# A change to a kernel

A Trainium2 kernel in raw Bass. Each change is traced through the code before it is run; then its result is given, and at the end why.

## The inputs

From the reference program:

~~~python
D_MODEL = 1024
BATCH = 1
SEQ = 256
DEPTH = 1
CHUNK = 64
HG_HEADS = 8
HG_DK = 64
HG_DV = 64
HG_WIDTH = HG_HEADS * HG_DK
CONV_WIDTH = 512
CONV_K = 3
N_BRANCH = 2
PEER_HEADS = 8
PEER_NKEYS = 128
PEER_N = PEER_NKEYS * PEER_NKEYS
PEER_QDIM = 256
PEER_HALF = PEER_QDIM // 2
PEER_TOPK = 16
PEER_BLOCK = 128
EPS = 1e-6
IN_SPLITS = [HG_WIDTH] * 4 + [CONV_WIDTH] * 3 + [N_BRANCH * D_MODEL]
IN_COLS = sum(IN_SPLITS)
DEPTH_2 = 2
HEAD_DIM = 64
SB_HEADS = 8
SB_WIDTH = SB_HEADS * HEAD_DIM
POOL_WINDOWS = (2, 4, 8, 16)
POOL_WIDTH = D_MODEL // 2
POOL_GROUP = POOL_WIDTH // len(POOL_WINDOWS)
EVEN_IN = 3 * SB_WIDTH + POOL_WIDTH
EVEN_MIX = SB_WIDTH + POOL_WIDTH
MOBA_HEADS = D_MODEL // HEAD_DIM
MOBA_WIDTH = MOBA_HEADS * HEAD_DIM
MOBA_BLOCK = 256
MOBA_TOPK = 3
MOBA_QCHUNK = 16
Q_BLOCK = 128
D_FF = 2816
N_EVEN = (DEPTH_2 + 1) // 2
N_ODD = DEPTH_2 // 2
RMS_EPS = 1e-6
_drawn_inputs = setup_inputs
def setup_inputs(seed=0):
    out = dict(first_inputs(seed))
    for name, value in second_inputs(seed + 1).items():
        if name != "x":
            out[name + "_2"] = value
    return out
def setup_inputs(seed=0):
    import zlib
    import numpy as np
    out = dict(_drawn_inputs(seed))
    spreads = {}
    factors = {'hg_lb_logits': 3.942, 'hg_out_norm_g': 3.575, 'norm_ffn_g': 2.842}
    for name, (base, spread) in spreads.items():
        noise = np.random.default_rng([zlib.crc32(name.encode()), seed]).standard_normal(out[name].shape)
        drawn = base * np.exp(spread * noise) if base else spread * noise
        out[name] = __import__('jax').numpy.asarray(drawn.astype(out[name].dtype))
    for name, factor in factors.items():
        out[name] = (out[name] * factor).astype(out[name].dtype)
    return out
~~~

## The kernel

This version passes the check below. Parts that the changes do not touch are left out, as marked.

~~~python
from contextlib import ExitStack
import numpy as np
import concourse.bass as bass
from concourse import mybir
from concourse.alu_op_type import AluOpType as ALU
STOP = None
ACT = mybir.ActivationFunctionType
AX_X = mybir.AxisListType.X
F32 = mybir.dt.float32
F32R = mybir.dt.float32r
U32 = mybir.dt.uint32
P = 128
T = 256
D = 1024
KT = D // P
TT = T // P
HEADS = 8
DH = 64
CHUNK = 64
NKEYS = 128
TOPK = 16
PEER_GROUPS = 16
D_FF = 2816
FT = D_FF // P
ODD_HEADS = 16
WINDOWS = (2, 4, 8, 16)
PAD = 16
# ... lines 28 to 30 left out
SCALE = DH ** -0.5
# ... lines 32 to 38 left out
GAINS = ["norm_mix_g", "norm_ffn_g", "norm_final_g", "norm_ffn1_0", "norm_mix_0", "norm_ffn2_0",
         "norm_ffn1_1", "norm_mix_1", "norm_ffn2_1", "norm_final"]
COL = {name: KT * i for i, name in enumerate(GAINS)}
# ... lines 42 to 74 left out
RAW, W_HI, W_LO = 0, RING * D, 2 * RING * D
# ... lines 76 to 87 stand in the diff
    first, at = {}, 0
    for name, n in STREAM[:end]:
        first[name] = at
# ... lines 91 to 94 left out
def tile_readers(first):
    order = []
    order += ["act"] * 20 + ["dve"] * 8 + ["act"] * 16
    order += ["dve"] * 8 + ["dve"] * 8
# ... lines 99 to 107 stand in the diff
    readers = tile_readers(first)
    tile_at = {}
# ... lines 110 to 115 left out
    def slab_of(name, i):
        return first[name] + i
    def tile_buf(j, half=0):
        return tile[:, 2 * (j % 2) + half, :]
    def reads(engine, j):
        return sum(r == engine for r in readers[:j + 1])
    with ExitStack() as ctx:
        def sb(name, at, shape, dt=F32):
            return nc.alloc_sbuf_tensor_at(name, [P] + shape, dt, offset=BASE + 4 * at)
        def sem(name):
            return ctx.enter_context(nc.semaphore(name))
        raw = sb("raw", RAW, [RING, D])
        w_hi = sb("w_hi", W_HI, [RING, D], F32R)
# ... lines 129 to 142 stand in the diff
        idx2_T = sb("idx2_T", MID + 8 * P + T, [T])
# ... lines 144 to 146 left out
        h32 = sb("h32", ARENA + 2560, [KT, T])
        sq = sb("sq", ARENA + 4608, [KT, T])
        A = ARENA + 6656
        mixc = sb("mixc", ARENA, [N_MIXC])
        ident = mixc[:, 0:P]
# ... lines 152 to 159 left out
        vv = sb("vv", A + 5120, [TT, 512])
# ... lines 161 to 167 left out
        S = sb("S", A + 19520, [4, 4, P])
# ... lines 169 to 172 left out
        X = sb("X", ARENA + 2560, [2, 4, T])
# ... lines 174 to 182 left out
        best = sb("best", A + 8320, [TT, HEADS, TOPK])
# ... lines 184 to 189 left out
        gts = sb("gts", A + 12416, [TT, HEADS, TOPK])
        gsum = sb("gsum", A + 12672, [TT, HEADS, 2])
        attc = sb("attc", ARENA, [N_ATTC])
        ident2 = attc[:, 0:P]
# ... lines 194 to 199 left out
        aq = sb("aq", A, [4, T])
        ak = sb("ak", A + 1024, [4, T])
        av = sb("av", A + 2048, [TT, 512])
        pu = sb("pu", A + 3072, [4, PAD + T])
# ... lines 204 to 208 left out
        bq = sb("bq", A, [KT, T])
        bk = sb("bk", A + 2048, [KT, T])
        bv = sb("bv", A + 4096, [TT, D])
# ... lines 212 to 214 left out
        acc = ctx.enter_context(nc.psum_tensor("acc", [P, KT, T], F32))
        front = ctx.enter_context(nc.psum_tensor("front", [P, 2, 2 * T], F32))
        tile = ctx.enter_context(nc.psum_tensor("tile", [P, 4, T], F32))
        banks = acc[:, :, :].rearrange("p (b a) t -> p b (a t)", b=4)
        fronts = front[:, :, :]
# ... lines 220 to 222 left out
        slab_used = sem("slab_used")
        pool_done = sem("pool_products_done")
        tile_read = {"act": sem("tile_read_by_act"), "dve": sem("tile_read_by_dve")}
        small_in = sem("small_inputs_landed")
        keys_in_sem = sem("keys_landed")
# ... lines 228 to 237 stand in the diff
        gate_ready = sem("gate_ready")
        hid_ready = sem("hid_ready")
# ... lines 240 to 257 left out
        y_lo_ready = sem("y_lo_ready")
# ... lines 259 to 263 left out
        gate_diff = sem("gate_diff")
# ... lines 265 to 281 left out
        u_ready = sem("pool_u_ready")
# ... lines 283 to 290 left out
        block = ctx.enter_context(nc.Block())
        def layer_stages():
            for name, stage in (("ffn0", ("ffn", 0)), ("even_in", ("even", 0)), ("ffn1", ("ffn", 1)),
                                ("ffn2", ("ffn", 2)), ("qkv", ("odd", 0)), ("ffn3", ("ffn", 3))):
# ... lines 295 to 300 stand in the diff
            sp.dma_start(cols[:, :], cols_in).then_inc(small_in, 16)
            sp.dma_start(lane[:, :, :], ones_in).then_inc(small_in, 16)
            for s in range(RING):
                sp.dma_start(raw[:, s, :], stream[s, :, :]).then_inc(landed[s], 16)
            sp.dma_start(mixc[:, :], mixc_in).then_inc(small_in, 16)
            with sp.Fori(1, NSLAB // RING) as turn:
                for s in range(RING):
                    sp.wait_ge(lo_ready, turn * RING + (s + 1 - RING))
                    sp.dma_start(raw[:, s, :], stream[bass.ds(turn * RING + s, 1), :, :]
                                 .rearrange("a p n -> (a p) n")).then_inc(landed[s], 16)
# ... lines 311 to 319 stand in the diff
            def link(ins):
                ins.then_inc(act_own, 1)
                own[0] += 1
                act.wait_ge(act_own, own[0])
            def split_hi(n, turn=None, per=0):
# ... lines 325 to 328 left out
                if turn is None:
                    act.wait_ge(landed[s], 16 * loads)
                    if n >= RING:
                        act.wait_ge(slab_used, n + 1 - RING)
                else:
# ... lines 334 to 362 stand in the diff
                    S0 = done + s
                    k = s % 2
# ... lines 365 to 373 stand in the diff
                step(0, n0)
                n = n0 + fronts_
                turns = 4 if fronts_ == 2 else 2
                loops = (steps - 1) // turns
                with act.Fori(0, loops) as turn:
                    for c in range(turns):
                        step(1 + c, n + c * per_step, turn, turns)
                        split_hi(n + c * per_step + fronts_ + RING, turn, turns * per_step)
                for s in range(1 + loops * turns, steps):
                    m = n + (s - 1) * per_step
# ... lines 384 to 393 stand in the diff
            for i in range(44):
                if i < 4:
                    take("w_in", i, kk[:, i, :], ACT.Sigmoid)
# ... lines 397 to 403 stand in the diff
                    take("w_in", i, cc[:, i - 16, :])
# ... lines 405 to 428 left out
            for m in range(8):
# ... lines 430 to 432 left out
                nc.scalar.copy(h_hi[:, m, :], h32[:, m, :]).then_inc(merged_hi, 1)
            n = first["w_out"]
            for m in range(8):
# ... lines 436 to 445 stand in the diff
                    split_hi(n + i + RING)
                act.wait_ge(gate_diff, 1)
                nc.scalar.activation(gts[:, :, :, :], gts[:, :, :, :], ACT.Exp).then_inc(gate_exp, 1)
# ... lines 449 to 452 left out
                with act.Fori(0, T // 16) as turn:
                    for b in range(4):
                        act.wait_ge(pick_used, turn * 16 + 4 * b + 4)
                        src = (fronts[:, b, :] if b < 2
                               else tile[:, 2 * b - 4:2 * b - 2, :].rearrange("p a t -> p (a t)"))
                        nc.scalar.copy(G[:, bass.ds(turn * 16 + 4 * b, 4), :],
# ... lines 459 to 495 stand in the diff
                                             scale=SCALE).then_inc(z_read, 1)
# ... lines 497 to 516 left out
                    for m in range(8):
                        act.wait_ge(slab_used, n + m + 1)
                        split_hi(n + m + RING)
# ... lines 520 to 532 stand in the diff
                        nc.scalar.copy(y_hi[:, 4 * half:4 * half + 4, :],
                                       y32[:, 4 * half:4 * half + 4, :]).then_inc(y_hi_ready, 1)
# ... lines 535 to 554 left out
                    for m in range(8):
# ... lines 556 to 562 stand in the diff
            def link(ins):
                ins.then_inc(dve_own, 1)
                own[0] += 1
                dve.wait_ge(dve_own, own[0])
            def split_lo(n, turn=None, per=0):
# ... lines 568 to 570 left out
                dve.wait_ge(hi_ready, n + 1 if turn is None else turn * per + (n + 1))
                nc.vector.tensor_tensor(w_lo[:, s, :], raw[:, s, :], w_hi[:, s, :].bitcast(F32),
# ... lines 573 to 597 stand in the diff
                                        ALU.subtract).then_inc(y_lo_ready, 1)
            def mlp(n0, steps, fronts_, done):
                per_step = fronts_ + 1
                def step(s, n, turn=None, turns=0):
                    S0 = done + s
                    k = s % 2
# ... lines 604 to 618 stand in the diff
                    nc.vector.tensor_tensor(mid_lo[:, k, :], hid[:, k, :], mid_hi[:, k, :].bitcast(F32),
                                            ALU.subtract).then_inc(mid_lo_ready, 1)
                step(0, n0)
                n = n0 + fronts_
                turns = 4 if fronts_ == 2 else 2
                loops = (steps - 1) // turns
                with dve.Fori(0, loops) as turn:
                    for c in range(turns):
                        step(1 + c, n + c * per_step, turn, turns)
                        split_lo(n + c * per_step + fronts_ + RING, turn, turns * per_step)
                for s in range(1 + loops * turns, steps):
                    m = n + (s - 1) * per_step
                    step(s, m)
                    split_lo(m + fronts_ + RING)
                split_lo(n0 + steps * per_step - 1 + RING)
# ... lines 634 to 641 left out
            nc.vector.tensor_tensor(lbw[:, 1, :], cols[:, COL["lb0"]:COL["lb0"] + 4], lbw[:, 0, :],
                                    ALU.subtract)
# ... lines 644 to 657 stand in the diff
            link(nc.vector.tensor_tensor(lbw[:, 6, :], lbw[:, 3, :], lbw[:, 5, :], ALU.mult))
            link(nc.vector.tensor_scalar(lbw[:, 7, :], lbw[:, 6, :], -1.0, 1.0, ALU.mult, ALU.add))
            n = first["w_in"]
            j0 = tile_at["w_in"]
# ... lines 662 to 776 left out
            for m in range(8):
# ... lines 778 to 787 left out
                nc.vector.tensor_tensor(h_lo[:, m, :], h32[:, m, :], h_hi[:, m, :].bitcast(F32),
                                        ALU.subtract).then_inc(merged_lo, 1)
            n = first["w_out"]
# ... lines 791 to 803 stand in the diff
                    for tt in range(TT):
# ... lines 805 to 812 left out
                    nc.vector.tensor_copy(top_f[:, :, i, :], top_i[:, :, i, :]).then_inc(keys_read, 1)
# ... lines 814 to 819 stand in the diff
                for tt in range(TT):
                    for h in range(HEADS):
# ... lines 822 to 829 left out
                        link(nc.vector.max_index(ix[:, 0:8], v[:, 0:8], cf))
# ... lines 831 to 839 stand in the diff
# ... lines 840 to 874 left out
# ... lines 875 to 892 stand in the diff
                    dve.wait_ge(slab_used, first[f"ffn{i}"] + 3 * FT)
# ... lines 894 to 912 stand in the diff
                            dve.wait_ge(pooled_ready, g)
                        for r in range(g + 1):
                            to = win[:, r % 2, :]
# ... lines 916 to 950 left out
                    n = first["even_out"]
# ... lines 952 to 963 stand in the diff
# ... lines 964 to 986 left out
                    n = first["w_o"]
# ... lines 988 to 999 stand in the diff
                return nc.tensor.matmul(out, lhsT, rhs, start=start, stop=stop, **kw)
            def wait_slab(n, turn=None, per=0):
                pe.wait_ge(lo_ready, n + 1 if turn is None else turn * per + (n + 1))
# ... lines 1003 to 1007 left out
            def free_tile(j):
# ... lines 1009 to 1019 stand in the diff
            def project_tokens(name, i, n, hi, lo):
                j = tile_at[name] + i
                free_tile(j)
                wait_slab(n)
                s = n % RING
                for tt in range(TT):
                    o = tile_buf(j)[:, tt * P:(tt + 1) * P]
                    for k in range(KT):
                        a, b = hi[:, k, tt * P:(tt + 1) * P], lo[:, k, tt * P:(tt + 1) * P]
                        c = slice(k * P, (k + 1) * P)
                        mm(o, a, w_hi[:, s, c], k == 0, False)
                        mm(o, b, w_hi[:, s, c], False, False)
# ... lines 1032 to 1042 stand in the diff
                        pe.wait_ge(sm, v)
                    else:
                        pe.wait_ge(sm, turn * turns + v)
# ... lines 1046 to 1055 stand in the diff
                def drain(s, n, turn=None, turns=0):
                    S0 = done + s
# ... lines 1058 to 1063 left out
                    ins.then_inc(slab_used, 1)
                feed(0, n0)
# ... lines 1066 to 1071 stand in the diff
                with pe.Fori(0, loops) as turn:
# ... lines 1073 to 1075 left out
                for s in range(2 + loops * turns, steps):
                    m = n + (s - 2) * per_step
# ... lines 1078 to 1085 stand in the diff
            def head(ap, h, tt):
# ... lines 1087 to 1139 left out
            n = first["w_out"]
# ... lines 1141 to 1156 stand in the diff
                        ins = mm(fronts[:, i % 2, tt * P:(tt + 1) * P], qT[:, i, tt * P:(tt + 1) * P],
# ... lines 1158 to 1164 stand in the diff
                pe.wait_ge(picks_ready, 1)
                for i in range(3):
                    for tt in range(TT):
                        src = gts[:, tt, :, :] if i == 2 else idx[:, i, tt, :, :]
# ... lines 1169 to 1188 left out
                mlp(first["peer"], NKEYS, 1, 0, True)
# ... lines 1190 to 1212 stand in the diff
                        k_ = ak[p:p + DH, h // 2, :]
# ... lines 1214 to 1238 left out
                    for m in range(8):
                        project("even_out", m, n + m, y_hi, y_lo)
# ... lines 1241 to 1247 stand in the diff
                            p = DH * (h % 2)
# ... lines 1249 to 1274 left out
                    for m in range(8):
# ... lines 1276 to 1282 stand in the diff
def slabs(inputs):
    w_in = inputs["w_in"][0]
    order = [512, 0, 1024, 1536, 2560, 3072, 2048]
# ... lines 1286 to 1288 left out
    parts.append(tiles(inputs["w_out"][0]))
# ... lines 1290 to 1308 left out
def kernel(**inputs):
# ... lines 1310 to 1332 left out
    for name in arrays:
        arrays[name] = np.ascontiguousarray(arrays[name])
        args.append(nc.dram_tensor(name, arrays[name].shape, F32, kind="ExternalInput").ap())
    args.append(nc.dram_tensor("out_t", (P, KT, T), F32, kind="ExternalOutput").ap())
# ... lines 1337 to 1340 left out
~~~

## The check

Each version is built for the chip and then run in the instruction-level simulator with its race detector on. The run must end, and the outputs must be finite and agree with the reference within bounds. A version can fail by a data race, a semaphore race, a deadlock, NaN or inf, wrong values, a read of memory that it has not written, or a refusal by the build. The simulator fills memory that was never written with NaN and refuses most reads of bytes that still belong to an earlier tile.

## Change 1, to the kernel above

~~~diff
--- before.py
+++ after.py
@@ -76,12 +76,14 @@
 H_HI = 3 * RING * D
 H_LO = H_HI + KT * T
 MID = H_LO + KT * T
-COLS = MID + 4 * 2 * T
+COLS = MID + 5 * 2 * T
 ONES = COLS + P
 RSTD = ONES + 2 * P
-ARENA = RSTD + T
+R_COL = RSTD + T
+ARENA = R_COL + 8
 X_AT = ARENA + P * T - KT * T
 assert (BASE + 4 * (ARENA + P * T)) <= 229344
+N_NORMS = {None: 10, "mix": 1, "peer": 3, "ffn0": 4, "even": 5, "ffn1": 6, "ffn2": 7, "odd": 8}[STOP]
 def stream_plan():
     names = [n for n, _ in STREAM]
     end = names.index(ENDS[STOP or "all"]) + 1
@@ -99,9 +101,9 @@
     if "wquery" in first:
         order += ["act"] * 16
     if "even_in" in first:
-        order += ["act"] * 16 + ["dve"] * 4 + ["dve"] * 8
+        order += ["dve"] * 8 + ["act"] * 4 + ["dve"] * 4 + ["dve"] * 4 + ["dve"] * 8
     if "qkv" in first:
-        order += ["act"] * 24 + ["dve"] * 8
+        order += ["dve"] * 16 + ["act"] * 8 + ["dve"] * 8
     return order
 def build(nc, stream, x_in, cols_in, ones_in, keys_in, wpool_in, mixc_in, attc_in, out):
     first, NSLAB = stream_plan()
@@ -129,14 +131,15 @@
         w_lo = sb("w_lo", W_LO, [RING, D], F32R)
         h_hi = sb("h_hi", H_HI, [KT, T], F32R)
         h_lo = sb("h_lo", H_LO, [KT, T], F32R)
-        gate = sb("gate", MID, [2, T])
-        hid = sb("hid", MID + 2 * T, [2, T])
-        mid_hi = sb("mid_hi", MID + 4 * T, [2, T], F32R)
-        mid_lo = sb("mid_lo", MID + 6 * T, [2, T], F32R)
+        scaled = sb("scaled", MID, [2, 2 * T])
+        hid = sb("hid", MID + 4 * T, [2, T])
+        mid_hi = sb("mid_hi", MID + 6 * T, [2, T], F32R)
+        mid_lo = sb("mid_lo", MID + 8 * T, [2, T], F32R)
         cols = sb("cols", COLS, [N_COLS])
         lane = sb("lane", ONES, [2, P])
         ones, iota = lane[:, 0, :], lane[:, 1, :]
         rstd = sb("rstd", RSTD, [T])
+        r_col = sb("r_col", R_COL, [TT])
         pick1 = sb("pick1", MID, [4, P])
         pick2 = sb("pick2", MID + 4 * P, [4, P])
         idx1_T = sb("idx1_T", MID + 8 * P, [T])
@@ -228,10 +231,16 @@
         attc_sem = sem("attention_constants_landed")
         dve_own = sem("dve_own_steps")
         act_own = sem("act_own_steps")
-        x_ready = sem("x_ready")
+        x_ready = sem("x_pairs_ready")
+        result_ready = sem("result_ready")
         squares = sem("norm_squares")
         sums = sem("norm_sums")
+        sq_summed = sem("norm_squares_added")
         roots = sem("norm_roots")
+        rstd_ready = sem("rstd_ready")
+        r_turned = sem("rstd_turned")
+        r_col_ready = sem("rstd_columns_ready")
+        scaled_ready = sem("front_scaled")
         h32_ready = sem("norm_h32")
         nh_hi = sem("norm_h_hi")
         nh_lo = sem("norm_h_lo")
@@ -295,6 +304,28 @@
                 if name in first:
                     yield stage
         FFN_GAIN = ["norm_ffn1_0", "norm_ffn2_0", "norm_ffn1_1", "norm_ffn2_1"]
+        def stage_gain(kind, i):
+            return FFN_GAIN[i] if kind == "ffn" else {"even": "norm_mix_0", "odd": "norm_mix_1"}[kind]
+        sources = [None, "w_out", 0]
+        x_pairs = 4
+        for kind, i in layer_stages():
+            sources.append({"ffn": x_pairs, "even": x_pairs, "odd": x_pairs}[kind]
+                           if (kind, i) not in (("ffn", 1), ("ffn", 3))
+                           else {1: "even_out", 3: "w_o"}[i])
+            if kind == "ffn":
+                x_pairs += 4
+        sources.append(x_pairs if STOP in (None, "ffn0", "ffn1", "ffn2") else None)
+        def wait_x(eng, q, k):
+            src = sources[q]
+            if isinstance(src, str):
+                eng.wait_ge(tile_read["dve"], reads("dve", tile_at[src] + k))
+            else:
+                eng.wait_ge(x_ready, src + k // 2 + 1)
+        SUM_AT = {"mlp": tile[:, 0, :], "project": front[:, 0, 0:T]}
+        sum_at = [SUM_AT["project"]] * 2 + [SUM_AT["project"]]
+        for kind, i in layer_stages():
+            sum_at.append(SUM_AT["mlp" if kind == "ffn" else "project"])
+        sum_at.append(SUM_AT["mlp"])
         @block.sync
         def _(sp):
             sp.dma_start(x[:, :, :], x_in).then_inc(small_in, 16)
@@ -311,9 +342,18 @@
             for n in range(NSLAB // RING * RING, NSLAB):
                 sp.wait_ge(lo_ready, n + 1 - RING)
                 sp.dma_start(raw[:, n % RING, :], stream[n, :, :]).then_inc(landed[n % RING], 16)
-            sp.wait_ge(x_ready, X_FINAL)
+            sp.wait_ge(result_ready, 1)
             sp.dma_start(out, (h32 if STOP is None else x)[:, :, :]).then_inc(out_done, 16)
             sp.wait_ge(out_done, 16)
+        @block.gpsimd
+        def _(pool):
+            for q in range(1, N_NORMS):
+                for k in range(0, KT, 2):
+                    wait_x(pool, q, k + 1)
+                    if k == 0:
+                        pool.wait_ge(sums, q)
+                    nc.gpsimd.tensor_tensor(sq[:, k:k + 2, :], x[:, k:k + 2, :], x[:, k:k + 2, :], ALU.mult)\
+                        .then_inc(squares, 1)
         @block.scalar
         def _(act):
             own = [0]
@@ -334,29 +374,27 @@
                     act.wait_ge(landed[s], turn * (16 * per // RING) + 16 * loads)
                     act.wait_ge(slab_used, turn * per + (n + 1 - RING))
                 nc.scalar.copy(w_hi[:, s, :], raw[:, s, :]).then_inc(hi_ready, 1)
-            def norm(q, x_count):
-                if q == 0:
-                    act.wait_ge(small_in, 64)
-                else:
-                    act.wait_ge(x_ready, x_count)
-                nc.scalar.activation(sq[:, :, :], x[:, :, :], ACT.Square).then_inc(squares, 1)
+            def root(q):
                 act.wait_ge(sums, q + 1)
-                nc.scalar.activation(rstd[:, :], front[:, 0, 0:T], ACT.Sqrt, scale=1.0 / D,
+                nc.scalar.activation(rstd[:, :], sum_at[q], ACT.Sqrt, scale=1.0 / D,
                                      bias=cols[:, COL["eps"]:COL["eps"] + 1]).then_inc(roots, 1)
-            def norm_hi(i):
-                for half in range(2):
-                    act.wait_ge(h32_ready, 2 * i + half + 1)
-                    nc.scalar.copy(h_hi[:, 4 * half:4 * half + 4, :],
-                                   h32[:, 4 * half:4 * half + 4, :]).then_inc(nh_hi, 1)
+            def operand_hi(q, i, gain):
+                for k in range(KT):
+                    wait_x(act, q, k)
+                    nc.scalar.activation(h_hi[:, k, :], x[:, k, :], ACT.Copy,
+                                         scale=cols[:, COL[gain] + k:COL[gain] + k + 1]).then_inc(nh_hi, 1)
             def take(name, i, out, func=ACT.Copy, scale=1.0):
                 j = tile_at[name] + i
                 act.wait_ge(slab_used, slab_of(name, i) + 1)
                 nc.scalar.activation(out, tile_buf(j), func, scale=scale).then_inc(tile_read["act"], 1)
-            def take_v(name, i, c, v, width):
+            def take_v(name, i, c, v, scaled_=True):
                 j = tile_at[name] + i
                 act.wait_ge(slab_used, slab_of(name, i) + 1)
-                nc.scalar.copy(v[:, :, c * P:(c + 1) * P],
-                               tile_buf(j).rearrange("p (a n) -> p a n", a=TT)).then_inc(tile_read["act"], 1)
+                for tt in range(TT):
+                    ins = nc.scalar.activation(v[:, tt, c * P:(c + 1) * P],
+                                               tile_buf(j)[:, tt * P:(tt + 1) * P], ACT.Copy,
+                                               scale=r_col[:, tt:tt + 1] if scaled_ else 1.0)
+                ins.then_inc(tile_read["act"], 1)
             def mlp(func, n0, steps, fronts_, done):
                 per_step = fronts_ + 1
                 def step(s, n, turn=None, turns=0):
@@ -365,9 +403,8 @@
                     spt, slt = turns, turns * per_step
                     if fronts_ == 2:
                         split_hi(n + RING, turn, slt)
-                    used = n + fronts_
-                    act.wait_ge(slab_used, used if turn is None else turn * slt + used)
-                    nc.scalar.activation(gate[:, k, :], fronts[:, k, 0:T], func).then_inc(gate_ready, 1)
+                    act.wait_ge(scaled_ready, S0 + 1 if turn is None else turn * spt + (S0 + 1))
+                    nc.scalar.activation(scaled[:, k, 0:T], scaled[:, k, 0:T], func).then_inc(gate_ready, 1)
                     split_hi(n + fronts_ - 1 + RING, turn, slt)
                     act.wait_ge(hid_ready, S0 + 1 if turn is None else turn * spt + (S0 + 1))
                     nc.scalar.copy(mid_hi[:, k, :], hid[:, k, :]).then_inc(mid_hi_ready, 1)
@@ -384,10 +421,15 @@
                     step(s, m)
                     split_hi(m + fronts_ + RING)
                 split_hi(n0 + steps * per_step - 1 + RING)
-            norm(0, 0)
+            act.wait_ge(small_in, 64)
+            nc.scalar.activation(sq[:, :, :], x[:, :, :], ACT.Square).then_inc(squares, 1)
+            root(0)
             for n in range(RING):
                 split_hi(n)
-            norm_hi(0)
+            for half in range(2):
+                act.wait_ge(h32_ready, 2 * half + 2)
+                nc.scalar.copy(h_hi[:, 4 * half:4 * half + 4, :],
+                               h32[:, 4 * half:4 * half + 4, :]).then_inc(nh_hi, 4)
             act.wait_ge(lb_diff, 1)
             nc.scalar.activation(lbw[:, 3:5, :], lbw[:, 1:3, :], ACT.Exp).then_inc(lb_exp, 1)
             n = first["w_in"]
@@ -397,7 +439,7 @@
                 elif i < 8:
                     take("w_in", i, qq[:, i - 4, :], ACT.Silu)
                 elif i < 12:
-                    take_v("w_in", i, i - 8, vv, 512)
+                    take_v("w_in", i, i - 8, vv, False)
                 elif i < 16:
                     take("w_in", i, hgs[:, i - 12, :], ACT.Silu)
                 elif i < 20:
@@ -436,10 +478,9 @@
                 act.wait_ge(slab_used, n + m + 1)
                 split_hi(n + m + RING)
             if "peer" in first:
-                norm(1, 1)
-                act.wait_ge(y_lo_ready, 2)
                 nc.scalar.dma_start(keysT[:, :, :], keys_in).then_inc(keys_in_sem, 16)
-                norm_hi(1)
+                operand_hi(1, 1, "norm_ffn_g")
+                root(1)
                 n = first["wquery"]
                 for i in range(16):
                     take("wquery", i, qT[:, i, :])
@@ -459,37 +500,30 @@
                                        src.rearrange("p (t j) -> p t j", t=4)).then_inc(g_copied, 1)
                 act.wait_ge(pick_used, T)
                 mlp(ACT.Gelu, first["peer"], NKEYS, 1, 0)
-                norm(2, 2)
-            stage_norm = 2
+                root(2)
+            q = 3
             done = NKEYS
-            x_count = 3
             attc_loaded = False
             for kind, i in layer_stages():
-                norm(stage_norm + 1, x_count)
+                operand_hi(q, q - 1, stage_gain(kind, i))
+                root(q)
                 if not attc_loaded:
                     attc_loaded = True
                     nc.scalar.dma_start(attc[:, :], attc_in).then_inc(attc_sem, 16)
                     nc.scalar.dma_start(wpool[:, :, :], wpool_in).then_inc(attc_sem, 16)
-                norm_hi(stage_norm)
-                stage_norm += 1
-                x_count += 1
+                q += 1
                 if kind == "ffn":
                     mlp(ACT.Silu, first[f"ffn{i}"], FT, 2, done)
                     done += FT
                 elif kind == "even":
                     n = first["even_in"]
                     for i in range(16):
-                        if i < 4:
-                            take("even_in", i, aq[:, i, :])
-                        elif i < 8:
-                            take("even_in", i, ak[:, i - 4, :])
-                        elif i < 12:
-                            take_v("even_in", i, i - 8, av, 512)
-                        else:
-                            if i == 12:
-                                act.wait_ge(u_ready, 1)
-                            take("even_in", i, pu[:, i - 12, PAD:PAD + T])
+                        act.wait_ge(slab_used, n + i + 1)
                         split_hi(n + i + RING)
+                        if 8 <= i < 12:
+                            if i == 8:
+                                act.wait_ge(r_col_ready, 2)
+                            take_v("even_in", i, i - 8, av)
                     for h in range(HEADS):
                         act.wait_ge(z_done, h + 1)
                         nc.scalar.activation(az[:, h, :], banks[:, h % 4, 0:3 * P], ACT.Copy,
@@ -520,13 +554,12 @@
                 else:
                     n = first["qkv"]
                     for i in range(24):
-                        if i < 8:
-                            take("qkv", i, bq[:, i, :], scale=SCALE)
-                        elif i < 16:
-                            take("qkv", i, bk[:, i - 8, :])
-                        else:
-                            take_v("qkv", i, i - 16, bv, D)
+                        act.wait_ge(slab_used, n + i + 1)
                         split_hi(n + i + RING)
+                        if i >= 16:
+                            if i == 16:
+                                act.wait_ge(r_col_ready, 3)
+                            take_v("qkv", i, i - 16, bv)
                     def take_heads(half):
                         act.wait_ge(bo_done, 8 * half + 8)
                         link(nc.scalar.copy(y32[:, 4 * half:4 * half + 4, :], tile[:, :, :]))
@@ -556,7 +589,7 @@
                         act.wait_ge(slab_used, n + m + 1)
                         split_hi(n + m + RING)
             if STOP is None:
-                norm(stage_norm + 1, x_count)
+                root(q)
         @block.vector
         def _(dve):
             own = [0]
@@ -573,25 +606,41 @@
                                         ALU.subtract).then_inc(lo_ready, 1)
             def col(name, i=0):
                 return cols[:, COL[name] + i:COL[name] + i + 1]
-            def norm_scale(q, gain, to, after=None):
+            def inverse_rms(q):
+                if q:
+                    dve.wait_ge(squares, 1 + 4 * q)
+                    link(nc.vector.tensor_tensor(sq[:, 0:4, :], sq[:, 0:4, :], sq[:, 4:8, :], ALU.add))
+                    link(nc.vector.tensor_tensor(sq[:, 0:2, :], sq[:, 0:2, :], sq[:, 2:4, :], ALU.add))
+                    nc.vector.tensor_tensor(sq[:, 0, :], sq[:, 0, :], sq[:, 1, :], ALU.add)\
+                        .then_inc(sq_summed, 1)
                 dve.wait_ge(roots, q + 1)
-                link(nc.vector.reciprocal(rstd[:, :], rstd[:, :]))
+                nc.vector.reciprocal(rstd[:, :], rstd[:, :]).then_inc(rstd_ready, 1)
+                dve.wait_ge(rstd_ready, q + 1)
+            def operand_lo(q, i, gain):
+                for k in range(KT):
+                    dve.wait_ge(nh_hi, 8 * i + k + 1)
+                    nc.vector.scalar_tensor_tensor(h_lo[:, k, :], x[:, k, :], col(gain, k),
+                                                   h_hi[:, k, :].bitcast(F32), ALU.mult, ALU.subtract)\
+                        .then_inc(nh_lo, 1)
+            def r_columns(count):
+                dve.wait_ge(r_turned, count)
+                nc.vector.tensor_copy(r_col[:, :], front[:, 1, 0:T:P]).then_inc(r_col_ready, 1)
+            def scale_x(gain, to, after=None):
                 for k in range(KT):
                     ins = nc.vector.scalar_tensor_tensor(to[:, k, :], x[:, k, :], col(gain, k), rstd[:, :],
                                                          ALU.mult, ALU.mult)
-                    if after is None:
-                        ins.then_inc(dve_own, 1)
-                        own[0] += 1
-                    elif k % 4 == 3:
+                    if after is not None and k % 2 == 1:
                         ins.then_inc(after, 1)
-            def norm(q, i, gain):
-                norm_scale(q, gain, h32, h32_ready)
-                for half in range(2):
-                    dve.wait_ge(nh_hi, 2 * i + half + 1)
-                    nc.vector.tensor_tensor(h_lo[:, 4 * half:4 * half + 4, :],
-                                            h32[:, 4 * half:4 * half + 4, :],
-                                            h_hi[:, 4 * half:4 * half + 4, :].bitcast(F32),
-                                            ALU.subtract).then_inc(nh_lo, 1)
+                return ins
+            def take(name, i, out, scale=None):
+                j = tile_at[name] + i
+                dve.wait_ge(slab_used, slab_of(name, i) + 1)
+                if scale is None:
+                    ins = nc.vector.tensor_tensor(out, tile_buf(j), rstd[:, :], ALU.mult)
+                else:
+                    ins = nc.vector.scalar_tensor_tensor(out, tile_buf(j), scale, rstd[:, :], ALU.mult,
+                                                         ALU.mult)
+                ins.then_inc(tile_read["dve"], 1)
             def y_low(count, a, b):
                 dve.wait_ge(y_hi_ready, count)
                 nc.vector.tensor_tensor(y_lo[:, a:b, :], y32[:, a:b, :], y_hi[:, a:b, :].bitcast(F32),
@@ -604,15 +653,25 @@
                     spt, slt = turns, turns * per_step
                     def wait(sm, v):
                         dve.wait_ge(sm, v if turn is None else turn * spt + v)
+                    used = n + fronts_
+                    dve.wait_ge(slab_used, used if turn is None else turn * slt + used)
+                    r = rstd[:, :]
                     if fronts_ == 2:
+                        r = r.unsqueeze(1).broadcast_to([P, 2, T])
+                        nc.vector.tensor_tensor(scaled[:, k, :].rearrange("p (a t) -> p a t", a=2),
+                                                fronts[:, k, :].rearrange("p (a t) -> p a t", a=2), r,
+                                                ALU.mult).then_inc(scaled_ready, 1)
                         split_lo(n + RING, turn, slt)
+                    else:
+                        nc.vector.tensor_tensor(scaled[:, k, 0:T], fronts[:, k, 0:T], r, ALU.mult)\
+                            .then_inc(scaled_ready, 1)
                     wait(gate_ready, S0 + 1)
                     if fronts_ == 2:
-                        other = fronts[:, k, T:2 * T]
+                        other = scaled[:, k, T:2 * T]
                     else:
                         other = (G[:, :, s] if turn is None
                                  else G[:, :, bass.ds(turn * turns + s, 1)].rearrange("p t a -> p (t a)"))
-                    nc.vector.tensor_tensor(hid[:, k, :], gate[:, k, :], other, ALU.mult)\
+                    nc.vector.tensor_tensor(hid[:, k, :], scaled[:, k, 0:T], other, ALU.mult)\
                         .then_inc(hid_ready, 1)
                     split_lo(n + fronts_ - 1 + RING, turn, slt)
                     wait(mid_hi_ready, S0 + 1)
@@ -644,14 +703,15 @@
             nc.vector.tensor_tensor(lbw[:, 2, :], cols[:, COL["lb1"]:COL["lb1"] + 4], lbw[:, 0, :],
                                     ALU.subtract).then_inc(lb_diff, 1)
             nc.vector.memset(uu[:, :, 0:2], 0.0)
-            norm_scale(0, "norm_mix_g", h32, h32_ready)
+            inverse_rms(0)
+            scale_x("norm_mix_g", h32, h32_ready)
             for n in range(RING):
                 split_lo(n)
             for half in range(2):
-                dve.wait_ge(nh_hi, half + 1)
+                dve.wait_ge(nh_hi, 4 * half + 4)
                 nc.vector.tensor_tensor(h_lo[:, 4 * half:4 * half + 4, :], h32[:, 4 * half:4 * half + 4, :],
                                         h_hi[:, 4 * half:4 * half + 4, :].bitcast(F32),
-                                        ALU.subtract).then_inc(nh_lo, 1)
+                                        ALU.subtract).then_inc(nh_lo, 4)
             dve.wait_ge(lb_exp, 1)
             link(nc.vector.tensor_tensor(lbw[:, 5, :], lbw[:, 3, :], lbw[:, 4, :], ALU.add))
             link(nc.vector.reciprocal(lbw[:, 5, :], lbw[:, 5, :]))
@@ -791,13 +851,9 @@
             for m in range(8):
                 add_tile("w_out", m)
                 split_lo(n + m + RING)
-            def x_updated():
-                dve.wait_ge(tile_read["dve"], x_reads[0])
-                dve.sem_inc(x_ready, 1)
-            x_reads = [reads("dve", tile_at["w_out"] + 7)]
-            x_updated()
             if "peer" in first:
-                norm(1, 1, "norm_ffn_g")
+                operand_lo(1, 1, "norm_ffn_g")
+                inverse_rms(1)
                 n = first["wquery"]
                 def best_keys(i):
                     dve.wait_ge(keys_done, i + 1)
@@ -814,6 +870,8 @@
                 for i in range(16):
                     dve.wait_ge(slab_used, n + i + 1)
                     split_lo(n + i + RING)
+                    if i == 1:
+                        r_columns(1)
                     if i >= 1:
                         best_keys(i - 1)
                 best_keys(15)
@@ -831,9 +889,13 @@
                         link(nc.vector.match_replace(cf, v[:, 0:8], cf, NEG))
                         link(nc.vector.max(v[:, 8:16], cf))
                         link(nc.vector.max_index(ix[:, 8:16], v[:, 8:16], cf))
-                nc.vector.tensor_tensor(gts[:, :, :, :], best[:, :, :, :],
-                                        best[:, :, :, 0:1].broadcast_to([P, TT, HEADS, TOPK]),
-                                        ALU.subtract).then_inc(gate_diff, 1)
+                link(nc.vector.tensor_tensor(gts[:, :, :, :], best[:, :, :, :],
+                                             best[:, :, :, 0:1].broadcast_to([P, TT, HEADS, TOPK]),
+                                             ALU.subtract))
+                for tt in range(TT):
+                    ins = nc.vector.tensor_scalar(gts[:, tt, :, :], gts[:, tt, :, :], r_col[:, tt:tt + 1],
+                                                  None, ALU.mult)
+                ins.then_inc(gate_diff, 1)
                 link(nc.vector.tensor_scalar(pos1[:, :, :, :], pos[:, :, :, :], 4, None,
                                              ALU.logical_shift_right))
                 link(nc.vector.tensor_scalar(pos2[:, :, :, :], pos[:, :, :, :], 15, None,
@@ -875,18 +937,17 @@
                 dve.wait_ge(pick_used, T)
                 mlp(first["peer"], NKEYS, 1, 0)
                 dve.wait_ge(slab_used, first["peer"] + 2 * NKEYS)
-                ins = nc.vector.tensor_copy(x[:, :, :], acc[:, :, :])
-                ins.then_inc(x_ready, 1)
-                norm_scale(2, "norm_final_g", x)
-                dve.wait_ge(dve_own, own[0])
-                dve.sem_inc(x_ready, 1)
+                for k in range(0, KT, 2):
+                    nc.vector.tensor_copy(x[:, k:k + 2, :], acc[:, k:k + 2, :]).then_inc(x_ready, 1)
+                inverse_rms(2)
+                scale_x("norm_final_g", x, x_ready)
             done = NKEYS
-            i_norm = 2
+            q = 3
             ys = 2
             for kind, i in layer_stages():
-                gain = FFN_GAIN[i] if kind == "ffn" else {"even": "norm_mix_0", "odd": "norm_mix_1"}[kind]
-                norm(i_norm + 1, i_norm, gain)
-                i_norm += 1
+                operand_lo(q, q - 1, stage_gain(kind, i))
+                inverse_rms(q)
+                q += 1
                 if kind == "ffn":
                     mlp(first[f"ffn{i}"], FT, 2, done)
                     done += FT
@@ -894,19 +955,25 @@
                     for b in range(4):
                         ins = nc.vector.scalar_tensor_tensor(x[:, 2 * b:2 * b + 2, :],
                                                              acc[:, 2 * b:2 * b + 2, :], 0.5,
-                                                             x[:, 2 * b:2 * b + 2, :], ALU.mult, ALU.add)
-                    ins.then_inc(x_ready, 1)
+                                                             x[:, 2 * b:2 * b + 2, :], ALU.mult, ALU.add)\
+                            .then_inc(x_ready, 1)
                 elif kind == "even":
                     dve.wait_ge(attc_sem, 32)
-                    dve.wait_ge(nh_lo, 2 * i_norm)
-                    nc.vector.memset(pu[:, :, 0:PAD], 0.0).then_inc(u_ready, 1)
+                    nc.vector.memset(pu[:, :, 0:PAD], 0.0)
                     nc.vector.memset(win[:, :, 0:PAD], 0.0)
                     n = first["even_in"]
                     for i in range(16):
-                        dve.wait_ge(slab_used, n + i + 1)
+                        if i == 2:
+                            r_columns(2)
+                        if i < 4:
+                            take("even_in", i, aq[:, i, :])
+                        elif i < 8:
+                            take("even_in", i, ak[:, i - 4, :])
+                        elif i >= 12:
+                            take("even_in", i, pu[:, i - 12, PAD:PAD + T])
                         split_lo(n + i + RING)
                     j0 = tile_at["even_in"]
-                    dve.wait_ge(tile_read["act"], reads("act", j0 + 15))
+                    dve.wait_ge(tile_read["dve"], reads("dve", j0 + 15))
                     for g, w in enumerate(WINDOWS):
                         src = pu[:, g, :]
                         if g:
@@ -952,12 +1019,15 @@
                     for m in range(8):
                         add_tile("even_out", m)
                         split_lo(n + m + RING)
-                    x_reads[0] = reads("dve", tile_at["even_out"] + 7)
-                    x_updated()
                 else:
                     n = first["qkv"]
                     for i in range(24):
-                        dve.wait_ge(slab_used, n + i + 1)
+                        if i == 2:
+                            r_columns(3)
+                        if i < 8:
+                            take("qkv", i, bq[:, i, :], SCALE)
+                        elif i < 16:
+                            take("qkv", i, bk[:, i - 8, :])
                         split_lo(n + i + RING)
                     for h in range(ODD_HEADS + 1):
                         if h < ODD_HEADS:
@@ -988,12 +1058,14 @@
                     for m in range(8):
                         add_tile("w_o", m)
                         split_lo(n + m + RING)
-                    x_reads[0] = reads("dve", tile_at["w_o"] + 7)
-                    x_updated()
+            if STOP in ("mix", "even", "odd"):
+                dve.wait_ge(tile_read["dve"], len([r for r in readers if r == "dve"]))
+            elif STOP is not None:
+                dve.wait_ge(x_ready, x_pairs if STOP != "peer" else 8)
             if STOP is None:
-                norm_scale(i_norm + 1, "norm_final", h32)
-                dve.wait_ge(dve_own, own[0])
-                dve.sem_inc(x_ready, 1)
+                inverse_rms(q)
+                link(scale_x("norm_final", h32))
+            dve.sem_inc(result_ready, 1)
         @block.tensor
         def _(pe):
             def mm(out, lhsT, rhs, start, stop, **kw):
@@ -1009,11 +1081,13 @@
                 if j >= 2:
                     r = readers[j - 2]
                     pe.wait_ge(tile_read[r], reads(r, j - 2))
-            def project(name, i, n, hi, lo):
+            def project(name, i, n, hi, lo, lows=None):
                 j = tile_at[name] + i
                 free_tile(j)
                 wait_slab(n)
                 for k in range(KT):
+                    if lows is not None:
+                        pe.wait_ge(nh_lo, lows + k + 1)
                     ins = three(tile_buf(j), n % RING, k * P, hi[:, k, :], lo[:, k, :],
                                 k == 0, k == KT - 1)
                 ins.then_inc(slab_used, 1)
@@ -1032,11 +1106,15 @@
                         ins = mm(o, a, w_lo[:, s, c], False, k == KT - 1)
                 ins.then_inc(slab_used, 1)
             def norm(q):
-                pe.wait_ge(squares, q + 1)
-                for k in range(KT):
-                    ins = mm(front[:, 0, 0:T], ones, sq[:, k, :], k == 0, k == KT - 1)
-                ins.then_inc(sums, 1)
-            def mlp(n0, steps, fronts_, done, seeded):
+                pe.wait_ge(sq_summed, q)
+                mm(sum_at[q], ones, sq[:, 0, :], True, True).then_inc(sums, 1)
+            def turn_rstd(q):
+                pe.wait_ge(rstd_ready, q + 1)
+                for tt in range(TT):
+                    ins = nc.tensor.transpose(front[:, 1, tt * P:(tt + 1) * P], rstd[:, tt * P:(tt + 1) * P],
+                                              ident if q < 3 else ident2)
+                ins.then_inc(r_turned, 1)
+            def mlp(n0, steps, fronts_, done, seeded, q=None):
                 per_step = fronts_ + 1
                 def wait(turn, turns, sm, v):
                     if turn is None:
@@ -1046,10 +1124,12 @@
                 def feed(s, n, turn=None, turns=0):
                     S0 = done + s
                     if s >= 2 or turn is not None:
-                        wait(turn, turns, hid_ready, S0 - 1)
+                        wait(turn, turns, scaled_ready, S0 - 1)
                     for f in range(fronts_):
                         wait_slab(n + f, turn, turns * per_step)
                         for k in range(KT):
+                            if q is not None and s == 0 and f == 0:
+                                pe.wait_ge(nh_lo, 8 * (q - 1) + k + 1)
                             ins = three(fronts[:, s % 2, f * T:(f + 1) * T], (n + f) % RING, k * P,
                                         h_hi[:, k, :], h_lo[:, k, :], k == 0, k == KT - 1)
                         ins.then_inc(slab_used, 1)
@@ -1066,6 +1146,8 @@
                 n = n0 + fronts_
                 turns = 4 if fronts_ == 2 else 2
                 feed(1, n)
+                if q is not None:
+                    norm(q)
                 drain(0, n + fronts_)
                 n += per_step
                 loops = (steps - 2) // turns
@@ -1078,8 +1160,11 @@
                     feed(s, m)
                     drain(s - 1, m + fronts_)
                 drain(steps - 1, n0 + steps * per_step - 1)
-            norm(0)
-            pe.wait_ge(nh_lo, 2)
+            pe.wait_ge(squares, 1)
+            for k in range(KT):
+                ins = mm(sum_at[0], ones, sq[:, k, :], k == 0, k == KT - 1)
+            ins.then_inc(sums, 1)
+            pe.wait_ge(nh_lo, 8)
             n = first["w_in"]
             for i in range(44):
                 (project_tokens if 8 <= i < 12 else project)("w_in", i, n + i, h_hi, h_lo)
@@ -1141,16 +1226,18 @@
             for m in range(8):
                 project("w_out", m, n + m, h_hi, h_lo)
             if "peer" in first:
-                norm(1)
                 for m in range(KT):
+                    wait_x(pe, 1, m)
                     ins = mm(acc[:, m, :], ident, x[:, m, :], m % 2 == 0, False, skip_group_check=True)
                 ins.then_inc(x_seeded, 1)
-                pe.wait_ge(nh_lo, 4)
+                norm(1)
                 pe.wait_ge(keys_in_sem, 16)
                 n = first["wquery"]
                 def key_scores(i):
                     j = tile_at["wquery"] + i
                     pe.wait_ge(tile_read["act"], reads("act", j))
+                    if i == 1:
+                        pe.wait_ge(r_col_ready, 1)
                     if i >= 2:
                         pe.wait_ge(keys_read, i - 1)
                     for tt in range(TT):
@@ -1158,7 +1245,9 @@
                                  keysT[:, i, :], True, True)
                     ins.then_inc(keys_done, 1)
                 for i in range(16):
-                    project("wquery", i, n + i, h_hi, h_lo)
+                    project("wquery", i, n + i, h_hi, h_lo, 8 if i == 0 else None)
+                    if i == 0:
+                        turn_rstd(1)
                     if i >= 1:
                         key_scores(i - 1)
                 key_scores(15)
@@ -1190,23 +1279,27 @@
                 norm(2)
             done = NKEYS
             q = 3
-            lows = 4
             ys = 2
             for kind, i in layer_stages():
-                norm(q)
+                lows = 8 * (q - 1)
                 q += 1
-                lows += 2
-                pe.wait_ge(nh_lo, lows)
                 if kind == "ffn":
-                    mlp(first[f"ffn{i}"], FT, 2, done, False)
+                    mlp(first[f"ffn{i}"], FT, 2, done, False, q - 1)
                     done += FT
                 elif kind == "even":
                     n = first["even_in"]
                     for i in range(16):
-                        (project_tokens if 8 <= i < 12 else project)("even_in", i, n + i, h_hi, h_lo)
+                        if 8 <= i < 12:
+                            project_tokens("even_in", i, n + i, h_hi, h_lo)
+                        else:
+                            project("even_in", i, n + i, h_hi, h_lo, lows if i == 0 else None)
+                        if i == 1:
+                            norm(q - 1)
+                            turn_rstd(q - 1)
                     for h in range(HEADS):
                         p = DH * (h % 2)
                         if h == 0:
+                            pe.wait_ge(tile_read["dve"], reads("dve", tile_at["even_in"] + 15))
                             pe.wait_ge(tile_read["act"], reads("act", tile_at["even_in"] + 15))
                         if h >= 4:
                             pe.wait_ge(z_read, h - 3)
@@ -1241,7 +1334,13 @@
                 else:
                     n = first["qkv"]
                     for i in range(24):
-                        (project_tokens if i >= 16 else project)("qkv", i, n + i, h_hi, h_lo)
+                        if i >= 16:
+                            project_tokens("qkv", i, n + i, h_hi, h_lo)
+                        else:
+                            project("qkv", i, n + i, h_hi, h_lo, lows if i == 0 else None)
+                        if i == 1:
+                            norm(q - 1)
+                            turn_rstd(q - 1)
                     pe.wait_ge(tile_read["act"], reads("act", tile_at["qkv"] + 23))
                     for h in range(ODD_HEADS + 2):
                         if h < ODD_HEADS:
@@ -1276,7 +1375,6 @@
                         project("w_o", m, n + m, y_hi, y_lo)
             if STOP is None:
                 norm(q)
-X_FINAL = {None: 10, "mix": 1, "peer": 3, "ffn0": 4, "even": 5, "ffn1": 6, "ffn2": 7, "odd": 8}[STOP]
 def tiles(w):
     K, N = w.shape
     return w.reshape(K // P, P, N // P, P).transpose(2, 1, 0, 3).reshape(N // P, P, K)
~~~

### Trace

1. Hunks in order.
- Layout: MID region grows to 10T, `r_col` added, ARENA shifts.
- `tile_readers`: even_in q/k/pool tiles and qkv q/k tiles move to DVE.
- Buffers: `gate` becomes `scaled` [2,2T].
- Semaphores added: `sq_summed`, `rstd_ready`, `r_turned`, `r_col_ready`, `scaled_ready`, `result_ready`.
- `sources`/`wait_x`/`sum_at`; sync waits `result_ready`; Pool computes squares.
- ACT: `operand_hi` on raw x, `root`, `take_v` with r_col scale.
- DVE: `inverse_rms`, `operand_lo`, `r_columns`, `take` with rstd, per-pair `x_ready`, gts scaling.
- PE: one-matmul `norm`, `turn_rstd`, per-k `nh_lo` waits, `scaled_ready` in `feed`, extra wait in even.

2. Layout. `scaled` covers MID..4T, `hid` 4T..6T, `mid_hi` 6T..8T, `mid_lo` 8T..10T, which equals `5 * 2 * T`. `r_col` has 8 words for 2. The growth is 520 words, 2080 bytes; BASE is on an omitted line, so the total cannot be formed.

3. Do the `x_ready` numbers agree? Peer copies four pairs (1..4) and `scale_x` adds four (5..8). `sources[2]` is 0, ffn0 gets 4, even gets 8 (ffn0's tail makes 9..12). ffn1 waits even_out tiles and makes 13..16. ffn2 gets 12, odd gets 16, ffn3 waits w_o tiles, the final norm gets 20. `sum_at` has 3+6+1 entries for q 0..9, and `N_NORMS[None]` is 10. These agree.

4. `squares`: ACT gives 1, Pool gives 4 per norm, and DVE waits `1 + 4 * q`. Pool's `wait_ge(sums, q)` keeps sq until the earlier matmul has read it. Pool touches only SBUF, which is legal. `nh_lo`: norm 0 gives 8, norm 1 reaches 16, and ffn0 waits 8*(3-1)+k+1 = 17..24. The counts close.

5. Does ACT overwrite `h_hi` while PE still projects w_out? `wait_x` for k=0 covers only tile 0, but the preceding ACT loop executes `act.wait_ge(slab_used, n + m + 1)` through m=7, so every w_out matmul has finished.

6. mlp, slot k. DVE waits `slab_used`, writes `scaled[:, k]`, and ACT waits `scaled_ready` S0+1. `feed(s)` waits `scaled_ready` S0-1, the count after step s-2, so the front bank is free. Step s+2 on DVE follows its own `gate_ready` wait of step s, so ACT no longer uses that slot. Deadlock question: in an ffn, PE runs feed(0) and feed(1) over slabs n0..n0+3 before `norm(q)`, while DVE sits in `inverse_rms`. The preceding splits reach n0-1+RING. RING's line is omitted; the loop strides 12 and 4 fit 4, which gives exactly these four slabs.

7. Norm banks. In ffn, sums go to `tile[:, 0, :]`; DVE's add order precedes `sq_summed`, and later tile writes follow scaled steps that need rstd, hence ACT's read. In project stages, sums use front bank 0 and the transpose uses front bank 1. In peer, `key_scores(1)` writes front bank 1 after `r_col_ready` 1. `key_scores(0)` writes bank 0 after PE saw `rstd_ready`, hence after ACT's root. No bank conflict appears.

8. Algebra. Peer scores stay unscaled for ranking; a positive factor per token keeps the order. The gate differences are multiplied by `r_col[:, tt:tt + 1]` before Exp. Fronts take rstd before the activation. `rstd` is alike on all partitions through the ones matmul, so the transposed column at 0 and 128 holds it per token. These are consistent.

9. bq/bk in odd: PE finally waits only `tile_read["act"]`. Could DVE's writes still be open? Tiles 16 and 17 call `free_tile`, which waits the DVE reads of tiles 14 and 15, so they are complete. In even, DVE's tiles 14 and 15 are covered by the added `pe.wait_ge(tile_read["dve"], ...)` at h == 0.

10. `turn_rstd` is a new reader of an identity: `ident if q < 3 else ident2`. For q=1 `ident` is in mixc, long in use. For even, q is 4, so the operand is `ident2 = attc[:, 0:P]`. The writer is `nc.scalar.dma_start(attc[:, :], attc_in).then_inc(attc_sem, 16)`, issued by ACT after `root(3)` in ffn0. Which wait orders it before PE's transpose?

11. The chain into `turn_rstd(4)` is as follows. PE projects even_in 0 and 1; their `free_tile` waits are on wquery 14 and 15, read by ACT before the DMA. `norm(4)` waits `sq_summed` 4. `turn_rstd` waits `rstd_ready` 5. DVE raises that inside `inverse_rms(4)`, which runs before DVE's `dve.wait_ge(attc_sem, 32)` in the even branch. Thus DVE's wait comes after the increment PE relies on.

12. Could another engine carry the order? ACT issues the DMA and continues into mlp with no `attc_sem` wait among its printed lines; issue order does not imply landing. Pool waits only x and sums. The stream DMAs use `landed` and a different issuer. PE's own stage loop is printed from its start to `turn_rstd` and contains no `attc_sem` wait. The few omitted mlp lines sit in drain and loop bodies shared by ffn and peer. The Trainium skill's DMA page states that the order an author has is the full completion increment on the semaphore; nothing here observes it.

13. The old order differed: DVE waited `attc_sem`, then raised `u_ready`, which ACT awaited at tile 12; PE's heads waited on ACT's tile reads. The change moves the first `ident2` read ahead of that chain. For qkv, q=7, the landing has been observed through even's tile reads, so only the q=4 transpose is exposed.

14. Effect: a whole ffn lies between issue and read, so the bytes have probably landed and values would be right. The access pair is nevertheless unordered on every schedule, which the race detector examines.

15. Forecast: counts, banks and algebra hold. The deciding fault is the DMA write of `attc` against PE's read of `ident2` in `turn_rstd(4)`, with no wait between them. A data race report is expected first; RING's value is a lesser uncertainty.

Verdict before the run: it fails with a data race (chance of passing: 10 in 100).

### Result

The version failed with a data race.

~~~text
RaceCondition: Single-core race (core 0)
READ(attc_108) without proper synchronization with prior op WRITE(attc_108) that updates attention_constants_landed to 16, but this READ only waited on attention_constants_landed >= 0. The prior op is SDMA packets on HWDGE queue of Activation (qActDynamicHW) engines 0,1,2,3,4,5,6,7,8,9,10,11,12,13,14,15 (#1 on engine 0).
Prior Instruction I-854 : ACT DMACopy out=[dt.float32@attc_108_set:[[2048, 128], [1, 2048]]] in=[dt.float32@attention_constants_set:[[2048, 128], [1, 2048]]] queue=qActDynamicHW mode=Copy oob_is_err=True cce_op=AluOpType.bypass single_packet=False ant_dge_precooked=True  update:S[attention_constants_landed]+=16
Current Instruction I-7489 :  PE Matmult wait:S[rstd_ready]>=5 out=[dt.float32@front_set+512:[[1024, 128], [1, 128]]] in=[dt.float32@attc_108_set:[[2048, 128], [1, 128]], dt.float32@rstd_60_set:[[256, 128], [1, 128]]] start_tensor_calc=True stop_tensor_calc=True is_transpose=True tile_size=(128, 128) tile_position=(0, 0) 
~~~

## Trying a fix

Steps 10 to 12 found this: the message's PE Matmult with `is_transpose=True`, waiting on `rstd_ready` >= 5, is `turn_rstd(4)` reading `ident2` without observing `attention_constants_landed`. PE needs the full 32, since the `attc` and `wpool` DMAs share `attc_sem`. `turn_rstd(7)` gets the same guard.

~~~diff
--- before.py
+++ after.py
@@ -1111,4 +1111,6 @@
             def turn_rstd(q):
                 pe.wait_ge(rstd_ready, q + 1)
+                if q >= 3:
+                    pe.wait_ge(attc_sem, 32)
                 for tt in range(TT):
                     ins = nc.tensor.transpose(front[:, 1, tt * P:(tt + 1) * P], rstd[:, tt * P:(tt + 1) * P],
~~~

ACT issues both DMAs in the first layer stage, before PE can reach `turn_rstd(4)`, and neither DMA depends on that transpose. A wait for 32 therefore orders the whole landing before the read and closes no cycle. No buffer or count changes. The remaining risk is a later fault that the first report hid, such as Pool's earlier `sq` writes over arena buffers whose lines are left out, or the changed even and odd stages. Chance of passing: 77 in 100.

The patched version passed the check.

The run confirms that the wait closes the reported pair and that no later fault shows in the simulator; the patched version was not run on a chip. It cures the fault and keeps the change whole. The shared count makes PE's transpose wait for `wpool` too. At `turn_rstd(7)` the wait adds no order, since PE has passed it at `turn_rstd(4)`.

## Why change 1 failed

The deciding rule, from the Trainium skill's page "DMA: Bandwidth & Descriptors", is that only the full completion increment shows that data has landed. Before the change, PE's heads were protected by a chain: DVE waited on `attc_sem`, raised `u_ready`, ACT awaited it at tile 12, and PE waited on ACT's tile reads.

On a chip. The chip lacks this order too, so a late DMA would give PE stale bytes. A whole ffn separates issue from read, so the bytes likely land in time there (not run).

The trace in hindsight. The forecast before the first run was right, and steps 10 to 12 decided it. Step 6 rests on a guess of RING as 4, and step 12 sets aside omitted `mlp` lines; the message bears out the latter, and the patched version's pass leaves no deadlock in the simulator. Step 14's early landing is not run.

To carry over. When a change adds a read of DMA-loaded data or moves one earlier, check that the reading engine, directly or through a chain of semaphores, has seen that DMA's full count before that read; a wait that another engine makes only after the increment that the reader relies on does not cover it.
